# A change to a kernel

A Trainium2 kernel in raw Bass. Each change is traced through the code before it is run; then its result is given, and at the end why.

## The inputs

From the reference program:

~~~python
D_MODEL = 1024
BATCH = 1
SEQ = 256
DEPTH = 2
MIX_WIDTH = D_MODEL
N_MIXERS = 4
GROUP_WIDTH = MIX_WIDTH // N_MIXERS
N_GROUP_HEADS = 4
HEAD_DIM = GROUP_WIDTH // N_GROUP_HEADS
SHORT_CONV_WIDTH = 3
CHUNK = 128
IDX_HEADS = 4
IDX_DIM = 64
TOPK_MAX = 256
CONF_CONV_WIDTH = 31
Q_BLOCK = 128
ROPE_THETA = 10000.0
FFN_HIDDEN = -(-8 * D_MODEL // (3 * 256)) * 256
NORM_EPS = 1e-6
LN_EPS = 1e-5
NEG = -1e30
SPLIT_SIZES = (GROUP_WIDTH, GROUP_WIDTH, GROUP_WIDTH,
               GROUP_WIDTH, GROUP_WIDTH,
               GROUP_WIDTH, GROUP_WIDTH, GROUP_WIDTH,
               IDX_HEADS * IDX_DIM, IDX_DIM, IDX_HEADS,
               GROUP_WIDTH, GROUP_WIDTH)
IN_COLS = sum(SPLIT_SIZES)
DEPTH_2 = 1
GRID_W = 64
CTX_LEN = 256
D_MIX = D_MODEL
D_MLSTM = D_MIX // 2
MLSTM_HEADS = 4
MLSTM_DH = D_MLSTM // MLSTM_HEADS
QKV_BLOCK = 4
N_QKV_BLOCKS = D_MLSTM // QKV_BLOCK
CONV_K = 3
D_FOURIER = D_MIX - D_MLSTM
FOURIER_GROUPS = 4
D_IN_PROJ = 2 * D_MLSTM + D_FOURIER
def setup_inputs(seed=0):
    out = dict(first_inputs(seed))
    for name, value in second_inputs(seed + 1).items():
        if name != "x":
            out[name + "_2"] = value
    return out
def setup_inputs(seed=0):
    import zlib
    import numpy as np
    out = dict(_drawn_inputs(seed))
    spreads = {}
    factors = {'gmlp_ln_b': 3.81,
     'b_conf': 3.083,
     'g_post_ffn_2': 4.79,
     'mlstm_norm_w_2': 2.848,
     'b_router_group_2': 2.685,
     'b_router_expert_2': 5.661}
    for name, (base, spread) in spreads.items():
        noise = np.random.default_rng([zlib.crc32(name.encode()), seed]).standard_normal(out[name].shape)
        drawn = base * np.exp(spread * noise) if base else spread * noise
        out[name] = jnp.asarray(drawn.astype(out[name].dtype))
    for name, factor in factors.items():
        out[name] = (out[name] * factor).astype(out[name].dtype)
    return out
~~~

## The kernel

This version passes the check below. Parts that the changes do not touch are left out, as marked.

~~~python
from contextlib import ExitStack
import numpy as np
import concourse.bass as bass
from concourse import mybir
F32, F32R, I32 = mybir.dt.float32, mybir.dt.float32r, mybir.dt.int32
ALU = mybir.AluOpType
ACT = mybir.ActivationFunctionType
AX = mybir.AxisListType
P = 128
T = 256
NT = T // P
D = 1024
KD = D // P
DEPTH = 2
# ... lines 15 to 29 left out
DH = MW // MH
# ... lines 31 to 34 left out
QUAD = 4
OVER = QUAD
NPASS = NE + OVER
GRID_W, POS_BASE, ROPE_THETA = 64, 10000.0, 10000.0
# ... lines 39 to 49 left out
K_ID, K_COS, K_SIN = 0, P, P + 2 * HD
# ... lines 51 to 68 left out
N_SCRATCH = 13400
class Banks:
    def __init__(self):
        self.count, self.at = [0] * 8, {}
    def add(self, bank, *names, times=1):
        for name in names:
            self.at[name] = (bank, self.count[bank])
            self.count[bank] += times
# ... lines 77 to 92 left out
def second_banks():
# ... lines 94 to 101 left out
    for n in range(4):
        b.add(n, f"tl{n}")
# ... lines 104 to 131 left out
    for n in range(4):
        b.add(4 + n, f"t2{n}")
# ... lines 134 to 136 left out
    for n in range(4):
        b.add(4 + n, f"first{n}")
# ... lines 139 to 143 left out
    b.add(5, "eD1", times=2 * NPASS - 1)
    b.add(6, "e6", times=6 * NPASS // QUAD)
    b.add(7, "e7", times=10 * NPASS // QUAD)
# ... lines 147 to 161 left out
    def ready(self, eng, name, i=0):
        bank, n = self.index(name, i)
        eng.wait_ge(self.filled[bank], n + 1)
    def moved(self, ins, name):
        ins.then_inc(self.drained[self.plan.at[name][0]], 1)
    def arrived(self, eng, name, i=0):
        bank, n = self.index(name, i)
        eng.wait_ge(self.drained[bank], n + 2)
# ... lines 170 to 186 left out
def build(nc, a, out):
    ctx = ExitStack()
    with ctx:
# ... lines 190 to 213 left out
        rstd = sb("rstd", [P, 8])
        table_i = ctx.enter_context(nc.sbuf_tensor("table_i", [P, QUAD + 1], I32))
        half = sb("half", [P, 8])
        scratch = sb("scratch", [P, N_SCRATCH])
# ... lines 218 to 230 left out
        ident = const[:, K_ID:K_ID + P]
# ... lines 232 to 295 left out
        xn2 = again.take(NT, D)
# ... lines 297 to 306 left out
        t1, t2, t3, t4 = (again.take(NT) for _ in range(4))
# ... lines 308 to 328 left out
        ctx_x = Region(scratch, N_SCRATCH, ctx_at).take(NT, D)
# ... lines 330 to 352 left out
        gpost = [xn2[0:2, 1, :], scratch[0:2, 2 * BLOCK:2 * BLOCK + D]]
# ... lines 354 to 365 left out
        ada_in, before_ada = m_in + [sem("ada4_in"), sem("ada5_in")], (2 * DEPTH, 2 * DEPTH, DEPTH, DEPTH, 0, 0)
# ... lines 367 to 373 left out
        ss_ready, rstd_ready, xn_ready = sem("ss_ready"), sem("rstd_ready"), sem("xn_ready")
# ... lines 375 to 400 left out
        def layer_results(l):
            return Results(filled, drained, LAY, [l * n for n in LAY.count])
        M01, M23 = 32 * DEPTH + 32, 16 * DEPTH + 32
        sec = Results(filled, drained, SEC, [DEPTH * n for n in LAY.count])
        B1, B0 = NFB // 2, (NFB + 1) // 2
        @block.sync
        def _(sp):
# ... lines 408 to 410 left out
            with sp.Fori(0, DEPTH) as l:
# ... lines 412 to 428 left out
                sp.wait_ge(drained[3], l * LAY.count[3] + 1)
# ... lines 430 to 454 left out
            for s in range(ADA):
                if s == 4:
                    sp.wait_ge(block_used[1], B1 * DEPTH + 1)
                if s == 5:
                    sp.wait_ge(filled[3], DEPTH * LAY.count[3])
# ... lines 460 to 462 left out
            sp.wait_ge(drained[3], DEPTH * LAY.count[3] + 1)
            sp.dma_start(gfin, a["g_final"].partition_broadcast(P)).then_inc(pos_in, 16)
            for t in range(NT):
                sp.dma_start(ctx_x[:, t, :], a["ctx"][t * P:(t + 1) * P, :]).then_inc(ctx_in, 16)
# ... lines 467 to 484 left out
            def load(src, c, q, after=True):
                if after:
                    i, kind = divmod(c - 4, 3)
                    sec.ready(sp, ("eG", "eU", "eD1")[kind], 2 * (QUAD * q + i))
# ... lines 489 to 512 left out
        def _(pe):
            def chain(out_, pairs, first=True, last=True):
                for n, (lhsT, rhs) in enumerate(pairs):
                    ins = pe.matmul(out_, lhsT, rhs, start=first and n == 0, stop=last and n == len(pairs) - 1,
                                    skip_group_check=not (first and last))
                return ins
            def split_chain(out_, pairs, first=True, last=True):
                n = len(pairs)
                for i, ((xh, xl), (wh, wl)) in enumerate(pairs):
                    pe.matmul(out_, xh, wh, start=first and i == 0, stop=False, skip_group_check=True)
                    pe.matmul(out_, xh, wl, start=False, stop=False, skip_group_check=True)
                    ins = pe.matmul(out_, xl, wh, start=False, stop=last and i == n - 1, skip_group_check=True)
                return ins
            pe.wait_ge(const_in, 16)
            with pe.Fori(0, DEPTH) as l:
# ... lines 528 to 530 left out
                def transposes(name, ready):
                    for t in range(NT):
                        pe.wait_ge(xn_ready, ready + t)
                        for b in range(2):
                            job = f"{name}_{t}{b}"
                            res.room(pe, job)
                            for k in range(4):
                                c = (4 * b + k) * P
                                ins = pe.transpose(to(job)[:, k * P:(k + 1) * P], xn[:, t, c:c + P], ident)
# ... lines 540 to 578 left out
                for t in range(NT):
# ... lines 580 to 582 left out
                    for c in range(3):
                        ins = pe.transpose(to(job)[:, c * P:(c + 1) * P],
                                           ri[:, t, 2 * c:2 * c + 2, :].rearrange("p h d -> p (h d)"), ident)
# ... lines 586 to 605 left out
                for t in range(NT):
                    for g in range(2):
                        ins = pe.transpose(to("cvT")[:, t * T + g * P:t * T + (g + 1) * P],
                                           conv[:, g, t * P:(t + 1) * P], ident)
                res.done(ins, "cvT")
                for t in range(NT):
# ... lines 612 to 614 left out
                    for c in range(4):
                        ins = pe.transpose(to(job)[:, c * P:(c + 1) * P],
                                           rq[:, t, 2 * c:2 * c + 2, :].rearrange("p h d -> p (h d)"), ident)
# ... lines 618 to 637 left out
                def mixed_rows(job, part, t):
                    for k in range(2):
                        ins = pe.transpose(to(job)[:, k * T + t * P:k * T + (t + 1) * P],
                                           ycat[:, t, part, k * P:(k + 1) * P], ident)
# ... lines 642 to 649 left out
                for g in range(2):
                    for t in range(NT):
                        ins = pe.transpose(to("cnT")[:, g * T + t * P:g * T + (t + 1) * P],
                                           conv_n[:, t, g * P:(g + 1) * P], ident)
                res.done(ins, "cnT")
                def out_proj(ks, first, last):
                    for n in range(4):
                        t, c = n // 2, n % 2
                        if first:
# ... lines 659 to 664 left out
                        ins = split_chain(bank[n][:, :], pairs, first, last)
                        if last:
# ... lines 667 to 671 left out
                for job, t, u in (("pT0", 0, 0), ("pT1a", 1, 0), ("pT1b", 1, 1)):
                    pe.wait_ge(exp_ready, 8 * l + 4 * t + 4)
                    res.room(pe, job)
                    for h in range(H):
                        ins = pe.transpose(to(job)[:, h * P:(h + 1) * P], lg[t][:, h, u * P:(u + 1) * P], ident)
# ... lines 677 to 710 left out
                def down(slot, j, i, first=False, last=False):
# ... lines 712 to 714 left out
                    for n in range(4):
                        t, c = n // 2, n % 2
                        if first:
                            res.room(pe, f"y{n}")
                        o = GU + j * D + c * 512
                        ins = split_chain(bank[n][:, :], [((a2[:, 0, j, t * P:(t + 1) * P], a2[:, 1, j, t * P:(t + 1) * P]),
                                                           (fw_h[:, 1 - slot, o:o + 512], fw_l[:, slot, o:o + 512]))], first, last)
                        if last:
# ... lines 723 to 728 left out
                down(0, 0, 0, first=True)
# ... lines 730 to 740 left out
                down(0, 1, NFB - 1, last=True)
# ... lines 742 to 744 left out
            with pe.Fori(0, 2) as i:
                for s in range(ADA):
                    sec.room(pe, f"ada{s}", i)
                    wh, wl = (w.rearrange("p (k n) -> p k n", k=KD) for w in (ada_h[s % 2][:, :], ada_l[s]))
                    for j in (1, 2, 3, 0):
                        if j:
                            pe.wait_ge(ada_lo, 3 * (ADA * i + s) + j)
                        else:
                            pe.wait_ge(ada_first, ADA * i + s + 1)
                        ins = split_chain(bank[s][0:2, :], [((cs2[:, 0, k, :], cs2[:, 1, k, :]), (wh[:, k, :], wl[:, k, :]))
                                                            for k in (2 * j, 2 * j + 1)], j == 1, j == 0)
                    sec.done(ins, f"ada{s}")
            for s in range(ADA):
                sec.arrived(pe, f"ada{s}", 1)
            sec.room(pe, "modT")
            for n, row in enumerate((0, 1, 3, 4)):
                for k in range(KD):
                    ins = pe.transpose(to("modT")[:, 2 * (KD * n + k):2 * (KD * n + k) + 2],
                                       modrow[:, row * D + k * P:row * D + (k + 1) * P], ident[0:2, 0:2])
            sec.done(ins, "modT")
            def gate(q):
                pe.wait_ge(gate_rows, q + 1)
                for n in (2 * q, 2 * q + 1):
                    o = (2 + 3 * q) * D + (n % 2) * 512
# ... lines 769 to 775 stand in the diff
                        if t == 0:
                            sec.room(pe, f"{name}{n}")
# ... lines 778 to 791 stand in the diff
            pe.wait_ge(w2_first, 2)
            pe.wait_ge(w2_lo, 2)
            for q, (hh, hl) in enumerate(((hc_h, h_l), (h1_h, hl_l))):
                for j in range(MH):
                    at = slice(j * P, (j + 1) * P)
                    if q == 0:
                        sec.room(pe, f"xm{j}")
                    for n in range(4):
                        if j == 0:
                            pe.wait_ge(h2_ready, 4 * q + n + 1)
                        ins = split_chain(to(f"xm{j}")[:, q * T:(q + 1) * T],
                                          [((wh[:, k, at], wl[:, k, at]), (hh[:, k, :], hl[:, k, :])) for k in (2 * n, 2 * n + 1)],
                                          n == 0, n == 3)
                    if q == 1:
                        sec.done(ins, f"xm{j}")
            wh, wl = columns(1, z_h)
            pe.wait_ge(w2_lo, 6)
            for q in range(2):
                sec.room(pe, f"z{q}")
                for g in range(2):
                    at = slice((2 * q + g) * P, (2 * q + g + 1) * P)
                    ins = split_chain(to(f"z{q}")[:, g * T:(g + 1) * T],
                                      [((wh[:, k, at], wl[:, k, at]), (h1_h[:, k, :], hl_l[:, k, :])) for k in range(KD)])
                sec.done(ins, f"z{q}")
# ... lines 816 to 865 left out
            for c in range(4):
                pe.transpose(to("rT")[:, c * ROWS:(c + 1) * ROWS], rr[0:ROWS, c * P:(c + 1) * P], ident[0:ROWS, 0:ROWS])
            for t in range(NT):
                ins = pe.transpose(to("rT")[:, (4 + t) * ROWS:(5 + t) * ROWS], cum[0:ROWS, CTX + t * P:CTX + (t + 1) * P],
                                   ident[0:ROWS, 0:ROWS])
            sec.done(ins, "rT")
            def head_scores(h):
                sec.room(pe, f"rb{h}")
                for d in range(2):
                    r = 32 * d + h
                    ins = pe.matmul(to(f"rb{h}")[:, d * T:(d + 1) * T], ident[0:ROWS, r:r + 1].to_broadcast([ROWS, P]),
# ... lines 877 to 902 left out
            for n in range(2):
                pe.wait_ge(m_in[n], M01 + 32)
            def out_proj2(ks, first, last):
                for n in range(4):
                    t, c = n // 2, n % 2
                    if first:
                        sec.room(pe, f"wo{n}")
                    ins = chain(bank[n][:, :],
                                [(yT[:, k, t * P:(t + 1) * P],
                                  m[:, k // 4, (k % 4) * D + c * 512:(k % 4) * D + (c + 1) * 512]) for k in ks], first, last)
                    if last:
                        sec.done(ins, f"wo{n}")
            for p in range(2):
                sec.arrived(pe, f"fy{p}")
            out_proj2((4, 5, 6, 7), True, False)
            for p in range(2):
                pe.wait_ge(hn_ready, 1)
                sec.room(pe, f"hT{p}")
                for g in range(2):
                    for t in range(NT):
                        h = 2 * p + g
                        ins = pe.transpose(to(f"hT{p}")[:, g * T + t * P:g * T + (t + 1) * P],
                                           h_rows[:, t, h * DH:(h + 1) * DH], ident)
                sec.done(ins, f"hT{p}")
# ... lines 927 to 933 stand in the diff
            for t in range(NT):
                sec.room(pe, f"rt{t}")
                sec.done(chain(to(f"rt{t}")[:, 0:NG + NE], [(h_rt[:, k, t * P:(t + 1) * P], w_rt[:, k, :]) for k in range(KD)]),
                         f"rt{t}")
            pe.wait_ge(chosen_ready, 1)
            sec.room(pe, "rank")
            before, ones = const[:, K_BEFORE:K_BEFORE + P], const[:, K_ONES:K_ONES + P]
            chain(to("rank")[:, 0:NE], [(before, chosen[:, 0, :])])
            chain(to("rank")[:, NE:2 * NE], [(ones, chosen[:, 0, :]), (before, chosen[:, 1, :])])
            sec.done(chain(to("rank")[:, 2 * NE:3 * NE], [(ones, chosen[:, t, :]) for t in range(NT)]), "rank")
            def gather(bank_, side, c):
                for kk in range(2):
                    k = 2 * c + kk
                    pairs = [(xn_p[:, t, k * P:(k + 1) * P], choice[:, side, t, :]) for t in range(NT) for xn_p in (xn_h, xn_l)]
                    for n, (lhsT, rhs) in enumerate(pairs):
                        ins = pe.matmul(bank_[:, kk * T:(kk + 1) * T], lhsT, rhs, start=n == 0, stop=n == 3)
                return ins
            def transposed_choice(bank_, side, n, i):
                for t in range(NT):
# ... lines 953 to 960 stand in the diff
                    for part in range(2):
                        ins = pe.matmul(bank[n][:, :], choice_t[:, i, t * P:(t + 1) * P],
                                        y2[:, part, c * 512:(c + 1) * 512], start=first and part == 0,
                                        stop=last and part == 1, skip_group_check=True)
                    if last:
                        sec.done(ins, f"ye{n}")
            def expert_pass(q, i, final=False):
                p, side = QUAD * q + i, i // 2
                more = not (final and i >= 2)
                for kind, name in enumerate(("eG", "eU")):
                    pe.wait_ge(lo_ready, 12 * p + 4 * kind + 4)
                    if kind == 0 and i % 2 == 0:
                        pe.wait_ge(xg_ready, 4 * (2 * q + side) + 4)
                    sec.room(pe, name, 2 * p)
                    o = (3 * i + kind) % 4
                    wh, wl = (v.rearrange("p (k n) -> p k n", k=KD) for v in (w_h[:, kind, :], w_l[:, o, :]))
                    xs = [xg[:, side, part, :, (i % 2) * P:(i % 2 + 1) * P] for part in range(2)]
                    sec.done(split_chain(to(name)[:, :], [((xs[0][:, k, :], xs[1][:, k, :]), (wh[:, k, :], wl[:, k, :]))
                                                          for k in range(KD)]), name)
                if more:
                    if i % 2 == 0:
# ... lines 982 to 998 stand in the diff
                pe.wait_ge(lo_ready, 12 * p + 12)
                sec.arrived(pe, "e6", 6 * q + HIDDEN_T[i])
                o = (3 * i + 2) % 4
                for c, name in enumerate(("eD0", "eD1")):
                    sec.room(pe, name, 2 * p)
                    pairs = []
                    for j in range(4):
                        at = slice(j * D + c * 512, j * D + (c + 1) * 512)
                        pairs.append(((aT2[:, 0, j, :], aT2[:, 1, j, :]), (w_h[:, 2, at], w_l[:, o, at])))
                    sec.done(split_chain(to(name)[:, :], pairs), name)
                if more and i % 2:
                    for n, (name, at) in enumerate((("e6", 6 * q + CHOSEN_T6[i]), ("e7", 10 * q + CHOSEN_T7[i]))):
                        sec.room(pe, name, at)
                        sec.done(transposed_choice(to(name), 1 - side, n, (i + 1 + n) % QUAD), name)
            pe.wait_ge(choice_ready, 1)
            for c in range(4):
                sec.room(pe, f"first{c}")
                sec.done(gather(to(f"first{c}"), 0, c), f"first{c}")
            for n in range(2):
                sec.room(pe, f"first_sT{n}")
                sec.done(transposed_choice(to(f"first_sT{n}"), 0, n, n), f"first_sT{n}")
            pe.wait_ge(y_zero, 3)
            scatter(QUAD - 1, first=True)
# ... lines 1022 to 1025 left out
            with pe.If(pe.value_load(table_i[0:1, OVER:OVER + 1], min_val=0, max_val=OVER) > 0):
                for i in range(QUAD):
                    expert_pass(NE // QUAD, i, final=True)
                sec.arrived(pe, "eD1", 2 * NPASS - 2)
            sec.arrived(pe, "eD1", 2 * NE - 2)
            scatter(QUAD - 1, last=True)
        @block.scalar
        def _(act):
            act.wait_ge(x_in, 16 * NT)
            with act.Fori(0, DEPTH) as l:
# ... lines 1036 to 1038 left out
                def copy(job, dst, src, func=ACT.Copy, last=True):
                    ins = act.activation(dst, src, func)
                    if last:
# ... lines 1042 to 1046 left out
                def rounded_first(dst, src):
                    for n in range(4):
                        at = slice(n * 1024, (n + 1) * 1024)
                        act.activation(dst[:, at], src[:, at], ACT.Copy).then_inc(w1_hi, 1)
                def rounded_in(dst, src, subs):
                    for n in subs:
                        at = slice(n * 1024, (n + 1) * 1024)
                        act.activation(dst[:, at], src[:, at], ACT.Copy).then_inc(in_hi, 1)
                squares(lambda t: act.wait_ge(drained[2 * t + 1], l * LAY.count[2 * t + 1] + 1))
# ... lines 1056 to 1073 left out
                def vqi_copy(t):
                    res.ready(act, f"vqi{t}")
                    copy(None, zi[:, t, 0:256], to(f"vqi{t}")[:, 256:512], last=False)
# ... lines 1077 to 1132 left out
                for job, dst in (("pT0", pT0), ("pT1a", pT1[:, 0]), ("pT1b", pT1[:, 1])):
                    res.ready(act, job)
                    copy(job, dst, to(job)[:, :].rearrange("p (h q) -> p h q", h=H))
# ... lines 1136 to 1159 left out
            def copy(job, dst, src):
                sec.ready(act, job)
                sec.moved(act.activation(dst, src, ACT.Copy), job)
# ... lines 1163 to 1170 left out
            act.wait_ge(block_used[1], B1 * DEPTH + 1)
            for n in range(2 * ADA):
                if n == 1:
                    act.wait_ge(drained[3], DEPTH * LAY.count[3] + 1)
                    for t in range(NT):
                        act.activation(xn2[:, 0, :], x[:, t, :], ACT.Square, accum_out=ss[:, t:t + 1]).then_inc(ss_ready, 1)
                        act.wait_ge(ss_ready, 4 * DEPTH + t + 1)
# ... lines 1178 to 1182 left out
            for n, (src, o) in enumerate(((ctx_x, 2), (x, 0))):
                for t in range(NT):
                    act.activation(xn2[:, 0, :], src[:, t, :], ACT.Square, accum_out=ss[:, o + t:o + t + 1])\
                       .then_inc(ss_ready, 1)
                    act.wait_ge(ss_ready, 4 * DEPTH + 2 + 2 * n + t + 1)
            def rounded_columns(s, high):
                act.wait_ge(m_in[s], (M01, M01, M23)[s] + 16)
                for j in range(4):
                    at = slice(j * 1024, (j + 1) * 1024)
                    act.activation(high[:, at], m[:, s, at], ACT.Copy).then_inc(w2_hi, 1)
            sec.ready(act, "ada4", 1)
            rounded_columns(0, xm_h)
            def gate(q):
                for n in (2 * q, 2 * q + 1):
                    copy(f"gate{n}", gb[:, q, (n % 2) * 512:(n % 2 + 1) * 512], to(f"gate{n}")[:, :])
            gate(0)
            def modulated(name, dst, kind, row, high=None):
                def rounded_rows(n):
                    sec.arrived(act, f"{name}{n}")
                    act.activation(high[:, 2 * n:2 * n + 2, :], dst[:, 2 * n:2 * n + 2, :], ACT.Copy).then_inc(h2_rounded, 1)
                for n in range(4):
                    sec.ready(act, f"{name}{n}")
                    for k in range(2):
                        f = 2 * n + k
                        ins = act.activation(dst[:, f, :], to(f"{name}{n}")[:, k * T:(k + 1) * T], ACT.Identity,
# ... lines 1208 to 1213 stand in the diff
            act.wait_ge(mod_ready, 1)
            modulated("tc", hC, 0, 1, hc_h)
            gate(1)
            modulated("tl", hT, 0, 0, h1_h)
            sec.ready(act, "ada5", 1)
            rounded_columns(1, z_h)
            act.wait_ge(zeros_ready, 1)
            for j in range(MH):
                copy(f"xm{j}", xmp[:, j, :, 1:1 + CTX], to(f"xm{j}")[:, :].rearrange("p (s t) -> p s t", s=2))
            for q in range(2):
                sec.ready(act, f"z{q}")
                sec.moved(act.activation(szT[:, 2 * q:2 * q + 2, :], to(f"z{q}")[:, :].rearrange("p (g t) -> p g t", g=2),
                                         ACT.Silu), f"z{q}")
            for j in range(MH):
                act.wait_ge(pre_ready, j + 1)
                act.activation(actT[:, j, :].rearrange("p (s t) -> p s t", s=2), pre[:, j % 2], ACT.Silu,
                               bias=prm2[:, C2_CONVB + j:C2_CONVB + j + 1]).then_inc(act_ready, 1)
            for n in range(12):
                if n % 3 < 2:
                    copy(f"qkv{n}", qkvT[:, n % 3, n // 3, :], to(f"qkv{n}")[:, :])
            rounded_columns(2, u_h)
            sec.ready(act, "gates")
            act.activation(gi[0:ROWS, :], to("gates")[0:ROWS, :], ACT.Identity, bias=prm2[0:ROWS, C2_IG:C2_IG + 1])
            sec.moved(act.activation(gf[0:ROWS, :], to("gates")[64:64 + ROWS, :], ACT.Copy), "gates")
# ... lines 1238 to 1271 left out
            def result_squares(name):
                for n in range(4):
                    sec.ready(act, f"{name}{n}")
                    act.activation(xn2[:, n // 2, (n % 2) * 512:(n % 2 + 1) * 512], bank[n][:, :], ACT.Square,
                                   accum_out=ss[:, n:n + 1]).then_inc(ss_ready, 1)
            result_squares("wo")
            for t in range(NT):
                act.wait_ge(x_ready, 2 + t + 1)
                act.activation(xn2[:, t, :], x[:, t, :], ACT.Square, accum_out=ss[:, t:t + 1]).then_inc(ss_ready, 1)
            modulated("t2", h_rt, 2, 0)
# ... lines 1282 to 1311 left out
            def expert_pass(q, i, final=False):
# ... lines 1313 to 1319 left out
                sec.ready(act, "e6", 6 * q + HIDDEN_T[i])
                act.activation(aT2[:, 0].rearrange("p j s -> p (j s)"), to("e6")[:, :], ACT.Copy).then_inc(hidden_rounded, 1)
                up = not (final and i == QUAD - 1)
                for c in range(2):
                    if c and up:
                        rounded(q, 3 * i + 4, (0,))
                    if more:
                        tokens = "e7", 1 - side, 2 * (i % 2) + c, 2 * p + 4 + c, 10 * q + PIECES[i][c]
# ... lines 1328 to 1330 left out
                for c, name in enumerate(("eD0", "eD1")):
# ... lines 1332 to 1336 left out
                if more and i % 2:
                    for n, name in enumerate(("e6", "e7")):
                        choices(name, (i + 1 + n) % QUAD, p + 1 + n)
            for c in range(4):
                gathered(f"first{c}", 0, c, c, 0)
                rounded_tokens(f"first{c}", 0, c, c, 0)
# ... lines 1343 to 1354 left out
        def _(dve):
            dve.memset(half[:, :], -0.5).then_inc(half_ready, 1)
            dve.wait_ge(const_in, 16)
            with dve.Fori(0, DEPTH) as l:
# ... lines 1359 to 1364 left out
                def norm(n):
                    for t in range(NT):
                        dve.wait_ge(rstd_ready, 4 * l + 2 * n + t + 1)
                        dve.tensor_scalar(xn[:, t, :], x[:, t, :], rstd[:, t:t + 1], None, ALU.mult).then_inc(xn_ready, 1)
                def gained_piece(name, gain, dst, n):
# ... lines 1370 to 1373 left out
                    res.moved(dve.tensor_tensor(dst[:, 4 * b:4 * b + 4, t * P:(t + 1) * P],
# ... lines 1375 to 1453 left out
                for r in range(TOPK // 8):
# ... lines 1455 to 1473 left out
                    if r == 6:
                        dve.wait_ge(norm_rstd, 2 * l + 1)
                        for t in range(NT):
                            dve.tensor_scalar(zg[:, t, G:2 * G], zg[:, t, G:2 * G], bnag[:, t, 0:1], rstd[:, 2 + t:3 + t],
# ... lines 1478 to 1508 left out
                for t in range(NT):
                    ins = dve.tensor_scalar(conv_n[:, t, :], to("cvT")[:, t * T:(t + 1) * T], bnag[:, 2 + t, 0:1],
                                            rstd[:, 4 + t:5 + t], ALU.subtract, ALU.mult)
# ... lines 1512 to 1568 left out
                    if n:
                        rest_of_h(n - 1)
                rest_of_h(3)
                rest_of_block(0, 0, range(4, 6))
                def ffn_hidden(j, i):
                    dve.wait_ge(silu_ready, 2 * NFB * l + 2 * i + j + 1)
                    dve.tensor_tensor(sga[:, j, :], sga[:, j, :], to(f"gu{j}")[:, T:2 * T], ALU.mult).then_inc(a_step, 1)
                    dve.wait_ge(a_step, 4 * (NFB * l + i) + 2 * j + 1)
                    dve.tensor_copy(a2[:, 0, j, :], sga[:, j, :]).then_inc(a_step, 1)
                    dve.wait_ge(a_step, 4 * (NFB * l + i) + 2 * j + 2)
                    res.moved(dve.tensor_tensor(a2[:, 1, j, :], sga[:, j, :], f32(a2[:, 0, j, :]), ALU.subtract), f"gu{j}")
                with dve.Fori(0, B1) as r:
                    for s in range(2):
                        ffn_hidden(0, 2 * r + s)
                        rest_of_block(1 - s, 2 * r + s + 1, range(0, 4))
                        ffn_hidden(1, 2 * r + s)
                        rest_of_block(1 - s, 2 * r + s + 1, range(4, 6))
                for j in range(2):
                    ffn_hidden(j, NFB - 1)
                add_to_x("y")
                assert S.n == DVE_STEPS, S.n
            S = Steps(dve, dve_step, DEPTH * DVE_STEPS)
            def to(job):
                return bank[SEC.at[job][0]]
# ... lines 1593 to 1602 stand in the diff
            dve.tensor_tensor(cs2[:, 1], cs, f32(cs2[:, 0]), ALU.subtract).then_inc(cs_ready, 1)
            def rest_of_chunk(i, s):
                for j in range(1, 4):
                    at = slice(j * 1024, (j + 1) * 1024)
                    dve.wait_ge(ada_hi, 4 * (ADA * i + s) + j + 1)
                    dve.tensor_tensor(ada_l[s][:, at], ada_w[s][:, at], f32(ada_h[s % 2][:, at]), ALU.subtract).then_inc(ada_lo, 1)
            def add_rows(i, s):
                sec.ready(dve, f"ada{s}", i)
                part = modrow[:, (ADA * i + s) * 512:(ADA * i + s + 1) * 512]
                sec.moved(dve.tensor_tensor(part, part, bank[s][0:2, :], ALU.add), f"ada{s}")
            rest_of_chunk(0, 0)
            dve.wait_ge(rows_in, 16)
            for n in range(2 * ADA):
                if n + 1 < 2 * ADA:
                    rest_of_chunk((n + 1) // ADA, (n + 1) % ADA)
                if n == 3:
                    dve.wait_ge(drained[3], DEPTH * LAY.count[3] + 1)
                    dve.wait_ge(pos_in, 32)
                    dve.wait_ge(rstd_ready, 4 * DEPTH + 2)
                    for t in range(NT):
                        S.then(dve.scalar_tensor_tensor(x[:, t, :], x[:, t, :], rstd[:, t:t + 1], gfin, ALU.mult, ALU.mult))
                        dve.tensor_tensor(x[:, t, :], x[:, t, :], pos[:, t, :], ALU.add).then_inc(x_ready, 1)
                add_rows(n // ADA, n % ADA)
            for s in range(ADA):
                sec.arrived(dve, f"ada{s}", 1)
            dve.wait_ge(gains_in, 32)
            for q in range(2):
                part = modrow[:, (2 + 3 * q) * D:(3 + 3 * q) * D]
                dve.tensor_tensor(part, part, gpost[q], ALU.mult).then_inc(gate_rows, 1)
            copy("modT", modc.rearrange("p n k r -> p (n k r)"), to("modT")[:, 0:64])
            sec.arrived(dve, "modT")
            for kind, gain in ((1, C2_PREMIX), (3, C2_PREFFN)):
                S.then(dve.tensor_scalar(modc[:, kind], modc[:, kind], 1.0, None, ALU.add))
                ins = dve.tensor_tensor(modc[:, kind], modc[:, kind],
                                        prm2[:, gain:gain + KD].unsqueeze(2).to_broadcast([P, KD, 2]), ALU.mult)
# ... lines 1638 to 1645 stand in the diff
                    dve.wait_ge(w2_hi, 4 * s + j + 1)
                    dve.tensor_tensor(w_l[:, s, at], m[:, s, at], f32(high[:, at]), ALU.subtract).then_inc(w2_lo, 1)
            def rest_of_rows(q, dst, src, high):
                for n in range(4):
                    part = (slice(None), slice(2 * n, 2 * n + 2), slice(None))
# ... lines 1651 to 1658 stand in the diff
            for j in range(MH):
                sec.arrived(dve, f"xm{j}")
                if j >= 2:
                    dve.wait_ge(act_ready, j - 1)
                for w in range(3):
                    c, shifted = prm2[:, C2_CONV + 4 * w + j:C2_CONV + 4 * w + j + 1], xmp[:, j, :, w:w + CTX]
                    if w == 0:
                        S.then(dve.tensor_scalar(pre[:, j % 2], shifted, c, None, ALU.mult))
                    else:
                        ins = dve.scalar_tensor_tensor(pre[:, j % 2], shifted, c, pre[:, j % 2], ALU.mult, ALU.add)
                        if w == 1:
                            S.then(ins)
                ins.then_inc(pre_ready, 1)
            dve.wait_ge(zeros_ready, 2)
            for c in range(4):
                copy(f"vt{c}", vtok[:, c, :, 0:DH], to(f"vt{c}")[:, :].rearrange("p (h d) -> p h d", h=MH))
            for j in range(MH):
                n = 3 * j + 2
                copy(f"qkv{n}", qkvT[:, 2, j, :], to(f"qkv{n}")[:, :])
            rest_of_columns(2, u_h)
            sec.arrived(dve, "gates")
            S.then(dve.tensor_scalar(gf[0:ROWS, :], gf[0:ROWS, :], prm2[0:ROWS, C2_FG:C2_FG + 1], None, ALU.add))
            dve.scalar_tensor_tensor(gx[0:ROWS, :], gf[0:ROWS, :], -1.0, gf[0:ROWS, :], ALU.mult, ALU.min).then_inc(f_abs, 1)
            dve.wait_ge(f_log, 2)
            S.then(dve.scalar_tensor_tensor(gf[0:ROWS, :], gf[0:ROWS, :], 0.0, gx[0:ROWS, :], ALU.min, ALU.subtract))
            def scan(dst, src, op, start):
                S.did(dve.tensor_tensor_scan(dst[0:MH, :], src[0:MH, :], src[0:MH, :], start, op, ALU.bypass))
                b = slice(32, 32 + MH)
                S.then(dve.tensor_tensor_scan(dst[b, CTX - 1::-1], src[b, CTX - 1::-1], src[b, CTX - 1::-1], start, op, ALU.bypass))
                S.then(dve.tensor_tensor_scan(dst[b, S2 - 1:CTX - 1:-1], src[b, S2 - 1:CTX - 1:-1], src[b, S2 - 1:CTX - 1:-1],
                                              dst[b, 0:1], op, ALU.bypass))
# ... lines 1690 to 1707 left out
            def combine(h):
                for d in range(2):
# ... lines 1710 to 1715 left out
                    for t in range(NT):
                        dst = h_rows[:, t, h * DH:(h + 1) * DH]
                        if d == 0:
                            ins = dve.tensor_scalar(dst, o[:, t, 0:DH], rq2[:, t:t + 1], None, ALU.mult)
                        else:
                            ins = dve.scalar_tensor_tensor(dst, o[:, t, 0:DH], rq2[:, t:t + 1], dst, ALU.mult, ALU.add)
# ... lines 1722 to 1735 left out
            for n in range(8):
                t, h = n // MH, n % MH
                part = h_rows[:, t, h * DH:(h + 1) * DH]
                ins = dve.tensor_scalar(part, part, bag[:, n, 0:1], rstd[:, n:n + 1], ALU.subtract, ALU.mult)
            ins.then_inc(hn_ready, 1)
            for h in range(MH):
                sec.arrived(dve, f"hT{h // 2}")
                S.then(dve.scalar_tensor_tensor(hm[:, h, :], actT[:, h, CTX:S2], prm2[:, C2_SKIP + h:C2_SKIP + h + 1], hm[:, h, :],
                                                ALU.mult, ALU.add))
                dve.tensor_tensor(yT[:, h, :], hm[:, h, :], szT[:, h, :], ALU.mult).then_inc(y_ready, 1)
            def gated_add(name, count, q, done):
                halves = [slice(c * 512, (c + 1) * 512) for c in range(2)]
                for t in range(NT):
                    dve.wait_ge(rstd_ready, 4 * DEPTH + count + t + 1)
                    for c in range(2):
                        n = 2 * t + c
                        sec.moved(dve.scalar_tensor_tensor(tmp[:, n, :], bank[n][:, :], rstd[:, t:t + 1], gb[:, q, halves[c]],
                                                           ALU.mult, ALU.mult), f"{name}{n}")
                    for c in range(2):
                        n = 2 * t + c
                        sec.arrived(dve, f"{name}{n}")
                        ins = dve.tensor_tensor(x[:, t, halves[c]], x[:, t, halves[c]], tmp[:, n, :], ALU.add)
                        if done is out_ready or c:
                            ins.then_inc(done, 1)
            def rest_of_piece(q, c, subs=range(4)):
                for j in subs:
                    at = slice(j * 1024, (j + 1) * 1024)
# ... lines 1763 to 1769 stand in the diff
                S.did(dve.tensor_tensor(xn_l[:, t, :], xn2[:, t, :], f32(xn_h[:, t, :]), ALU.subtract))
            for i in range(QUAD):
                S.did(dve.tensor_copy(pick_w[:, i, 2:2 + P], ident))
            rest_of_piece(0, 0)
            dve.wait_ge(router_in, 32)
            for t in range(NT):
                sec.ready(dve, f"rt{t}")
                ins = dve.tensor_tensor(logit[:, t, :], to(f"rt{t}")[:, 0:NG + NE], b_rt, ALU.add)
                sec.moved(ins, f"rt{t}")
            for t in range(NT):
                sec.arrived(dve, f"rt{t}")
            def over(v, n):
                return v.unsqueeze(2).to_broadcast([P, NT, n])
            def first_max(dst, best, src, n):
                rank = const[:, K_RANK + NE - n:K_RANK + NE].unsqueeze(1).to_broadcast([P, NT, n])
                S.then(dve.tensor_reduce(best, src, AX.X, ALU.max))
                S.then(dve.tensor_tensor(dst, src, over(best, n), ALU.is_equal))
                S.then(dve.tensor_tensor(dst, dst, rank, ALU.mult))
                S.then(dve.tensor_reduce(t4, dst, AX.X, ALU.max))
                S.then(dve.tensor_tensor(dst, dst, over(t4, n), ALU.is_equal))
            first_max(gsel, t1, logit[:, :, 0:NG], NG)
            dve.tensor_tensor(gd, logit[:, :, 0:NG], over(t1, NG), ALU.subtract).then_inc(g_diff, 1)
            el = expert_l[:, :, 0:NE]
# ... lines 1793 to 1804 left out
            first_max(p2, t2, el, NE)
            dve.tensor_tensor(chosen, p1, p2, ALU.add).then_inc(chosen_ready, 1)
            dve.tensor_tensor(t3, t2, t1, ALU.subtract).then_inc(e_diff, 1)
# ... lines 1808 to 1812 left out
            S.then(dve.tensor_scalar(t2, t3, 1.0, None, ALU.add))
            S.then(dve.reciprocal(t2, t2))
            S.then(dve.tensor_tensor(t1, t1, t2, ALU.mult))
            S.then(dve.tensor_tensor(t2, t3, t1, ALU.mult))
            dve.wait_ge(chosen_ready, 1)
            S.then(dve.tensor_tensor(p1, p1, over(t1, NE), ALU.mult))
            S.then(dve.tensor_tensor(p2, p2, over(t2, NE), ALU.mult))
# ... lines 1820 to 1844 left out
            def expert_pass(q, i, final=False):
# ... lines 1846 to 1863 left out
                sec.moved(dve.tensor_tensor(aT2[:, 1].rearrange("p j s -> p (j s)"), to("e6")[:, :],
                                            f32(aT2[:, 0].rearrange("p j s -> p (j s)")), ALU.subtract), "e6")
# ... lines 1866 to 1871 left out
                for c, name in enumerate(("eD0", "eD1")):
                    if c:
                        ahead_of(4, 2)
                        if more and i % 2:
                            for n, (bank_, at) in enumerate((("e6", 6 * q + CHOSEN_T6[i]), ("e7", 10 * q + CHOSEN_T7[i]))):
# ... lines 1877 to 1918 left out
        def _(pool):
# ... lines 1920 to 1924 left out
            def root(S, dst, src, n, scale, eps, ready):
                v = ms[:, dst:dst + n]
# ... lines 1927 to 1931 left out
                pool.tensor_tensor(rstd[:, dst:dst + n], v, half[:, 0:n], ALU.pow).then_inc(ready, 1)
            def row_roots(S, count, o=0):
                for t in range(NT):
                    pool.wait_ge(ss_ready, count + t + 1)
                    root(S, o + t, ss[:, o + t:o + t + 1], 1, 1.0 / D, EPS, rstd_ready)
            with pool.Fori(0, DEPTH) as l:
                res = layer_results(l)
                S = Steps(pool, pool_step, l * POOL_STEPS)
                def rest_of(hi, count, dst, src, high, subs, done):
                    for i, n in enumerate(subs):
                        at = slice(n * 1024, (n + 1) * 1024)
                        pool.wait_ge(hi, count + i + 1)
                        settle(pool, passed)
                        pool.tensor_tensor(dst[:, at], src[:, at], f32(high[:, at]), ALU.subtract).then_inc(done, 1)
# ... lines 1946 to 1992 left out
            S = Steps(pool, pool_step, DEPTH * POOL_STEPS)
            N = 4 * DEPTH
# ... lines 1995 to 2031 left out
            def result_root(count):
                for t in range(NT):
                    pool.wait_ge(ss_ready, N + count + 2 * t + 2)
                    S.then(pool.tensor_tensor(ms[:, 6 + t:7 + t], ss[:, 2 * t:2 * t + 1], ss[:, 2 * t + 1:2 * t + 2], ALU.add))
                    root(S, t, ms[:, 6 + t:7 + t], 1, 1.0 / D, EPS, rstd_ready)
# ... lines 2037 to 2044 left out
def constants():
# ... lines 2046 to 2067 left out
    rows = T // GRID_W
    pos = np.concatenate([np.repeat(table(rows), GRID_W, 0), np.tile(table(GRID_W), (rows, 1))], -1)
# ... lines 2070 to 2076 left out
def layouts(i):
# ... lines 2078 to 2083 left out
    a["prm"] = np.stack([np.concatenate([
        columns(i["g_mix"][l], i["g_ffn"][l], i["w_conv_a"][l], i["w_conf"][l], i["b_conf"][l], i["conf_ln_g"][l],
                i["conf_ln_b"][l]), i["b_s"][l].T], 1) for l in range(DEPTH)])
    a["gmlp_ln"] = np.concatenate([i["gmlp_ln_g"], i["gmlp_ln_b"]], 1)
    a["w_s"] = i["w_s"].transpose(0, 3, 1, 2).reshape(DEPTH, P, H * P)
# ... lines 2089 to 2092 left out
    a["ffn"] = np.concatenate([in_blocks(i["w_gate"], FB), in_blocks(i["w_up"], FB),
                               by_partition(i["w_down"].reshape(DEPTH, NFB, FB, D))], 3)
# ... lines 2095 to 2122 left out
def kernel(**inputs):
# ... lines 2124 to 2130 left out
    return run_bass_kernel_spmd(nc, [arrays], core_ids=[0]).results[0]["out"].reshape(1, T, D)
~~~

## The check

Each version is built for the chip and then run in the instruction-level simulator with its race detector on. The run must end, and the outputs must be finite and agree with the reference within bounds. A version can fail by a data race, a semaphore race, a deadlock, NaN or inf, wrong values, a read of memory that it has not written, or a refusal by the build. The simulator fills memory that was never written with NaN and refuses most reads of bytes that still belong to an earlier tile.

## Change 1, to the kernel above

~~~diff
--- before.py
+++ after.py
@@ -769,7 +769,7 @@
                     sec.room(pe, f"gate{n}")
                     sec.done(pe.matmul(bank[n][:, :], ident[0:2, 0:1].to_broadcast([2, P]), modrow[:, o:o + 512],
                                        start=True, stop=True), f"gate{n}")
-            def transposes2(name, ready):
+            def transposes2(name, ready, rows):
                 for t in range(NT):
                     pe.wait_ge(xn_ready, ready + t)
                     for n in range(4):
@@ -778,14 +778,14 @@
                         for k in range(2):
                             c = (2 * n + k) * P
                             ins = pe.transpose(to(f"{name}{n}")[:, k * T + t * P:k * T + (t + 1) * P],
-                                               xn2[:, t, c:c + P], ident)
+                                               rows[:, t, c:c + P], ident)
                         if t == NT - 1:
                             sec.done(ins, f"{name}{n}")
             XN = 4 * DEPTH
             gate(0)
-            transposes2("tc", XN + 1)
+            transposes2("tc", XN + 1, ctx_x)
             gate(1)
-            transposes2("tl", XN + 3)
+            transposes2("tl", XN + 3, xn2)
             def columns(s, high):
                 return (w.rearrange("p (k n) -> p k n", k=KD) for w in (high, w_l[:, s, :]))
             wh, wl = columns(0, xm_h)
@@ -927,7 +927,7 @@
             for h in range(0, MH, 2):
                 pe.wait_ge(y_ready, h + 2)
                 out_proj2((h, h + 1), False, h + 2 == MH)
-            transposes2("t2", XN + 5)
+            transposes2("t2", XN + 5, xn2)
             for n in range(4):
                 sec.arrived(pe, f"t2{n}")
             pe.wait_ge(router_in, 32)
@@ -953,8 +953,8 @@
                     ins = pe.matmul(bank_[:, t * (P + 2):(t + 1) * (P + 2)], choice[:, side, t, n * P:(n + 1) * P],
                                     pick_w[:, i, 2 - 2 * t:P + 4 - 2 * t], start=True, stop=True)
                 return ins
-            def scatter(i, first=False, last=False):
-                for n in range(4):
+            def scatter(i, results=range(4), first=False, last=False):
+                for n in results:
                     t, c = n // 2, n % 2
                     if first:
                         sec.room(pe, f"ye{n}")
@@ -982,17 +982,18 @@
                         pe.wait_ge(choice_ready, 2 * q + side + 2)
                     sec.room(pe, "e7", 10 * q + PIECES[i][0])
                     sec.done(gather(to("e7"), 1 - side, 2 * (i % 2)), "e7")
+                sec.arrived(pe, "eD1", 2 * p - 2)
+                if i in (1, 3):
+                    sec.arrived(pe, "e6", 6 * q - 1 + 3 * (i // 2))
+                else:
+                    sec.arrived(pe, "e7", 10 * q - 6 + 5 * (i // 2))
+                scatter((i - 1) % QUAD, (0, 1))
                 sec.arrived(pe, "eU", 2 * p)
                 sec.room(pe, "e6", 6 * q + HIDDEN_T[i])
                 for j in range(4):
                     ins = pe.transpose(to("e6")[:, j * P:(j + 1) * P], hidden[:, j * P:(j + 1) * P], ident)
                 sec.done(ins, "e6")
-                sec.arrived(pe, "eD1", 2 * p - 2)
-                if i in (1, 3):
-                    sec.arrived(pe, "e6", 6 * q - 1 + 3 * (i // 2))
-                else:
-                    sec.arrived(pe, "e7", 10 * q - 6 + 5 * (i // 2))
-                scatter((i - 1) % QUAD)
+                scatter((i - 1) % QUAD, (2, 3))
                 if more:
                     sec.room(pe, "e7", 10 * q + PIECES[i][1])
                     sec.done(gather(to("e7"), 1 - side, 2 * (i % 2) + 1), "e7")
@@ -1208,6 +1209,8 @@
                                              scale=modc[:, kind + 1, f, row:row + 1], bias=modc[:, kind, f, row:row + 1])
                     sec.moved(ins, f"{name}{n}")
                     if high is not None and n:
+                        if n == 1:
+                            sec.ready(act, f"{name}3")
                         rounded_rows(n - 1)
                 if high is not None:
                     rounded_rows(3)
@@ -1593,10 +1596,10 @@
             def copy(job, dst, src):
                 sec.ready(dve, job)
                 sec.moved(dve.tensor_copy(dst, src), job)
-            def normed(count, src, o):
+            def normed(count, src, dst, o):
                 for t in range(NT):
                     dve.wait_ge(rstd_ready, 4 * DEPTH + count + t + 1)
-                    dve.tensor_scalar(xn2[:, t, :], src[:, t, :], rstd[:, o + t:o + t + 1], None, ALU.mult).then_inc(xn_ready, 1)
+                    dve.tensor_scalar(dst[:, t, :], src[:, t, :], rstd[:, o + t:o + t + 1], None, ALU.mult).then_inc(xn_ready, 1)
             dve.wait_ge(silu_c, 1)
             dve.tensor_copy(cs2[:, 0], cs).then_inc(cs_ready, 1)
             dve.wait_ge(cs_ready, 1)
@@ -1638,8 +1641,8 @@
                 if kind == 1:
                     S.then(ins)
             ins.then_inc(mod_ready, 1)
-            dve.wait_ge(rstd_ready, 4 * DEPTH + 6)
-            normed(2, ctx_x, 2)
+            normed(2, ctx_x, ctx_x, 2)
+            normed(4, x, xn2, 0)
             def rest_of_columns(s, high, subs=range(4)):
                 for j in subs:
                     at = slice(j * 1024, (j + 1) * 1024)
@@ -1651,8 +1654,6 @@
                     dve.wait_ge(h2_rounded, 4 * q + n + 1)
                     dve.tensor_tensor(dst[part], src[part], f32(high[part]), ALU.subtract).then_inc(h2_ready, 1)
             rest_of_columns(0, xm_h, (2, 3))
-            sec.ready(dve, "tc3")
-            normed(4, x, 0)
             rest_of_rows(0, h_l, hC, hc_h)
             rest_of_rows(1, hl_l, hT, h1_h)
             rest_of_columns(1, z_h)
@@ -1763,7 +1764,7 @@
                     dve.wait_ge(hi_ready, 48 * q + 4 * c + j + 1)
                     dve.tensor_tensor(w_l[:, c % 4, at], m[:, c % 4, at], f32(w_h[:, c % 3, at]), ALU.subtract).then_inc(lo_ready, 1)
             gated_add("wo", 6, 0, x_ready)
-            normed(8, x, 0)
+            normed(8, x, xn2, 0)
             for t in range(NT):
                 dve.wait_ge(xn_ready, 4 * DEPTH + 4 + t + 1)
                 S.then(dve.tensor_copy(xn_h[:, t, :], xn2[:, t, :]))
~~~

### Trace

1. The hunks, in order.
- `transposes2` gains `rows`. The "tc" call reads `ctx_x`, while "tl" and "t2" read `xn2`. PSUM jobs `tc0..3`, `tl0..3`, `t2{n}` are unchanged.
- `scatter` gains `results=range(4)`, touching banks 0 to 3, `choice_t` and `y2`.
- `expert_pass` on PE: the `eD1` and `e6`/`e7` waits and scatter results (0, 1) move ahead of the `hidden` transposes. Results (2, 3) stay after them.
- `modulated` on ACT: a new `sec.ready(act, f"{name}3")` at n == 1.
- `normed` on DVE gains `dst`.
- DVE: `dve.wait_ge(rstd_ready, 4 * DEPTH + 6)` goes. `normed(2, ctx_x, ctx_x, 2)` now runs in place, and `normed(4, x, xn2, 0)` follows at once.
- The later `sec.ready(dve, "tc3")` and the old `normed(4, x, 0)` go.
- `normed(8, x, xn2, 0)` names its destination.

2. Names and arguments. `scatter(QUAD - 1, first=True)` and `scatter(QUAD - 1, last=True)` use keywords, so the new second position does not capture them. Inside the pass, `scatter((i - 1) % QUAD, (0, 1))` puts the tuple in `results`. The printed `transposes2` calls all give three arguments, and the printed `normed` calls give four. `ctx_x` and `xn2` are both `take(NT, D)`, so `rows[:, t, c:c + P]` has the same shape in each. The operands are legal.

3. Does splitting the scatter make PE wait on itself? The moved waits are `eD1` at 2p - 2, a drain of the preceding pass's down-projection, and `e6` at 6q - 1 + 3(i // 2) or `e7` at 10q - 6 + 5(i // 2). For p = 5, q = 1, i = 1 these are eD1 index 8 and e6 index 5. The `e6` transposes which PE now issues later are at 6q + `HIDDEN_T[i]`, a use belonging to this pass. The awaited e6 use is the last one of quad 0, from `CHOSEN_T6` at i = 3, issued by PE at the end of the pass before. For p = 6, i = 2, the e7 index is 10 - 6 + 5 = 9, again a chosen-transpose of the previous pass. Nothing awaited depends on the `hidden` transposes now behind it. For i = 0 and p = 0 the indices are negative relative to the job's first use and the job's unchanged place in its bank handles them, with the same arguments as before. No cycle appears.

4. Does the split change the sums? Banks 0 and 1 get their two matmuls earlier, banks 2 and 3 later, each with `start=first and part == 0`. Within every bank the order of accumulation is as before. The reads of `choice_t` and `y2` still follow the waits. `y2` is rewritten only after this pass's `eD0`/`eD1`, which PE issues after scatter (2, 3). This place closes.

5. Does the new `sec.ready(act, "tc3")` deadlock? PE finishes all of tc in `transposes2("tc", ...)` after `xn_ready` at XN + 2 and room in banks 4 to 7 or wherever tc lies. At n == 1 ACT has already moved tc0 and issued tc1's activation. PE's tc3 needs `xn_ready`, which DVE raises in the in-place `normed`, and DVE waits on nothing of ACT's `modulated` there. For "tl", PE passes `gate(1)` first, whose copies ACT issues before `modulated("tl")`. Both complete, and the same wait orders the first write into `high` after PE's last read of `ctx_x`. Where `hC` and `hc_h` lie against `ctx_x` stands in left-out lines.

6. The in-place context write: is ACT still reading `ctx_x`? ACT's lines are `act.activation(xn2[:, 0, :], src[:, t, :], ACT.Square, accum_out=ss[...]).then_inc(ss_ready, 1)`, in the order context t = 0, 1, then x t = 0, 1. With DEPTH = 2 these raise `ss_ready` to 11, 12, 13 and 14. Pool's `row_roots` waits `count + t + 1` for each row and raises `rstd_ready` per row. `normed(2, ctx_x, ctx_x, 2)` waits `rstd_ready` 8 + 2 + t + 1 = 11, then 12. At 11 the square that read context row 0 has completed, and at 12 the one for row 1. The in-place rows are safe against ACT.

7. What did the removed wait for 4 * DEPTH + 6 = 14 protect? All four squares dump their elementwise result in the same `xn2[:, 0, :]`, whichever t they have. The old DVE code wrote `xn2` only after 14, when all four dumps were done. Now the first write of `xn2` by DVE is `normed(4, x, xn2, 0)` at t = 0. It waits 8 + 4 + 0 + 1 = 13 and writes `xn2[:, 0, :]`. Value 13 follows Pool's root for x row 0, which waited `ss_ready` 13. The fourth square, x row 1, is what raises `ss_ready` to 14, and it also writes `xn2[:, 0, :]`. Its only gate is ACT's own `act.wait_ge(ss_ready, 4 * DEPTH + 2 + 2 * n + t + 1)`, which for n = 1, t = 0 is 13. So `ss_ready` = 13 releases ACT's fourth square and Pool's root together, and the root's 13 releases DVE's write. Neither write waits on the other.

8. Does another edge order them? DVE's waits before that point are `ada_hi`, `rows_in`, `x_in`-side loads, `ada{s}`, `gains_in` and `modT`. ACT's `ada_hi` work precedes the squares in its queue, and `modT` comes from PE after `ada` drains, neither of them following the fourth square. The first waits on later ACT work are `w2_hi` in `rest_of_columns(0, xm_h, (2, 3))`, placed after `normed(4, ...)`. Pool's root for t = 0, as printed, does not wait for `ss_ready` 14. The call sites of `row_roots` are left out, but its body raises `rstd_ready` row by row, and DVE's own wait ladder of counts fits that.

9. The architecture overview of the Trainium skill states that engines run in parallel and that only semaphores order them. A write-write pair on `xn2[:, 0, :]` between ScalarE and VectorE is therefore unordered. If the square lands late, it also leaves x row 1 squared in place of normalised row 0, which PE then transposes for "tl". Timing may well let the square, about 1024 elements, end before Pool's several steps do, so values could come out right, but the order is not guaranteed.

10. Other removed wait: `sec.ready(dve, "tc3")` kept `xn2` until PE had read the context rows there. PE now reads `ctx_x`, so that removal is sound. DVE's read of `gpost[0]` in `xn2[0:2, 1, :]` precedes on its own queue, with `modT` waits and semaphore steps between. `normed(8, ...)` is as before.

11. Weighing: the scatter split, the ACT wait and the in-place context close. The fault is the unordered pair on `xn2[:, 0, :]`: ACT's square of x row 1 and DVE's normalised x row 0, opened by dropping the wait for 4 * DEPTH + 6. It is present on every schedule as a missing order, while wrong values need an unlucky one. The forecast is that the race detector reports a data race first.

Verdict before the run: it fails with a data race (chance of passing: 6 in 100).

### Result

The version failed with a data race.

~~~text
RaceCondition: Single-core race (core 0)
WRITE(scratch) without proper synchronization with prior op WRITE(scratch) which is Activation instruction #397, but this WRITE is only synchronized with Activation instructions through #396.
Prior Instruction I-4414 : ACT Activation wait:S[ss_ready]>=13 out=[dt.float32@scratch_set+8208:[[13400, 128], [1, 1024]], dt.float32@ss_set+1:[[4, 128], [1, 1]]] in=[dt.float32@x_set+1024:[[2048, 128], [1, 1024]], 0, 1, 0] func=ActivationFunctionType.Square  update:S[ss_ready]++1
Current Instruction I-6133 : DVE TensorScalarPtr wait:S[rstd_ready]>=13 out=[dt.float32@scratch_set+8208:[[13400, 128], [1, 1024]]] in=[dt.float32@x_set:[[2048, 128], [1, 1024]], dt.float32@rstd_set:[[8, 128], [1, 1]]] op0=AluOpType.mult reverse0=False op1=AluOpType.bypass reverse1=False apply_transpose=False is_tensor_scalar_addr=False is_scalar_tensor_tensor=False is_tensor_tensor_scan=False negate_second_output=False  update:S[xn_ready]++1
~~~

## Trying a fix

Steps 7 and 8 found this fault. `I-4414`, Activation #397, is ACT's square of x row 1; `I-6133` is `normed(4, x, xn2, 0)` at t = 0, with `rstd_ready` 13. Both write scratch+8208. A wait for 14 must precede that call; the context rows need none.

~~~diff
--- before.py
+++ after.py
@@ -1643,4 +1643,5 @@
             ins.then_inc(mod_ready, 1)
             normed(2, ctx_x, ctx_x, 2)
+            dve.wait_ge(rstd_ready, 4 * DEPTH + 6)
             normed(4, x, xn2, 0)
             def rest_of_columns(s, high, subs=range(4)):
~~~

Pool raises `rstd_ready` to 14 only after `ss_ready` has reached 14, so all four dumps into `xn2[:, 0, :]` precede DVE's write. The in-place context rows still start at 11 and 12. No awaited square or root needs the delayed rows, so no cycle arises. The remaining risk is a second race hidden behind the first, likely where `hC` or `hc_h` shares bytes with `ctx_x`, or in the split scatter; their placement is left out. Chance of passing: 87 in 100.

The patched version passed the check.

The pass confirms that waiting for 14 before `normed(4, x, xn2, 0)` closes the reported race and that no further fault shows in this check; the patched version was not run on a chip. It cures the fault. It gives up the overlap of the first `x` row's normalising with ACT's fourth square, while the in-place context rows keep their earlier start. No run tested the scatter split alone. The forecast's fear about `hC` and `hc_h` was a guess at left-out lines.

## Why change 1 failed

The deciding rule, that engines are ordered only by semaphores, is in the architecture overview of the Trainium skill. Before the change, the wait for `4 * DEPTH + 6` stood ahead of every `xn2` write of `normed` there, and Pool raises that count only after the last square has completed. A chip is exposed as well: a late square would overwrite the normalised `x` row 0 (not run).

The trace in hindsight. Step 7 decided it.

Two false items. Step 3 gives the awaited chosen transposes to the pass before. `e6` index 5 and `e7` index 9 are the last uses of quad 0, which PE issues at the end of p = 3, two passes before p = 5 and three before p = 6. They are still earlier in PE's queue, so the finding of no cycle stands. Step 8 says "DVE's waits before that point are `ada_hi`, `rows_in`, `x_in`-side loads, `ada{s}`, `gains_in` and `modT`". The printed DVE lines wait on `pos_in`, not `x_in`, and also on `silu_c`, `cs_ready`, `drained[3]` and `rstd_ready` 10, 11 and 12. None of these follows the fourth square, so the finding stands. Step 4's "banks 2 and 3 later" holds only against banks 0 and 1: the change leaves the matmuls into banks 2 and 3 after the `hidden` transposes, where they already stood.

Step 3's indices for the `e6` and `e7` uses, and step 4's claim about when `y2` is rewritten, rest on left-out lines. The patched version keeps the scatter split and the in-place context, and its pass shows no fault in them for this check.

To carry over. When a wait is removed and a write moves earlier, list every earlier writer and reader of the destination, including discarded elementwise outputs of accumulating activations, and check that each of them is still ordered before the write, by a wait that remains or by another chain of semaphores.
